# A change to a kernel

A Trainium2 kernel in raw Bass. Each change is traced through the code before it is run; then its result is given, and at the end why.

## The inputs

From the reference program:

~~~python
D_MODEL = 1024
BATCH = 1
SEQ = 512
DEPTH = 2
CTX_LEN = 256
GRID_W = 64
EPS = 1e-6
MLSTM_HEADS = 4
MLSTM_HEAD_DIM = D_MODEL // 8
MLSTM_WIDTH = MLSTM_HEADS * MLSTM_HEAD_DIM
MLSTM_CHUNK = 128
FORGET_BIAS = 4.0
SGU_GROUPS = 4
SGU_WIDTH = D_MODEL // 4
SGU_CHUNK = 128
CONV_WIDTH = D_MODEL // 4
CONV_K = 31
MIX_WIDTH = MLSTM_WIDTH + SGU_WIDTH + CONV_WIDTH
FFN_HIDDEN = int(math.ceil(8 * D_MODEL / 3 / 256)) * 256
Q_OFF = 0
K_OFF = MLSTM_WIDTH
V_OFF = 2 * MLSTM_WIDTH
O_OFF = 3 * MLSTM_WIDTH
GATE_OFF = 4 * MLSTM_WIDTH
SGU_OFF = GATE_OFF + 4 * MLSTM_HEADS
CONV_OFF = SGU_OFF + 2 * SGU_WIDTH
IN_COLS = CONV_OFF + 2 * CONV_WIDTH
HEAD_DIM = 64
PLE_DIM = 256
ROPE_THETA = 10000.0
BLOCK = 128
N_MIXERS = 3
LN_EPS = 1e-5
DEEPNORM_ALPHA = (2 * DEPTH) ** 0.25
DEEPNORM_BETA = (8 * DEPTH) ** -0.25
A_GROUPS = ((128, 1), (512, 4), (2048, 16))
A_HEADS = D_MODEL // HEAD_DIM
A_WIDTH = A_HEADS * HEAD_DIM
A_IN = 3 * len(A_GROUPS) * A_WIDTH + A_WIDTH
def setup_inputs(seed=0):
    out = dict(first_inputs(seed))
    for name, value in second_inputs(seed + 1).items():
        if name != "x":
            out[name + "_2"] = value
    return out
def setup_inputs(seed=0):
    import zlib
    import numpy as np
    out = dict(_drawn_inputs(seed))
    spreads = {}
    factors = {'norm1_g': 6.718,
     'mlstm_g': 21.536,
     'sgu_ln_g': 8.0,
     'sgu_ln_b': 8.0,
     'sgu_b': 8.0,
     'conv_b': 8.0,
     'conv_ln_g': 27.886,
     'conv_ln_b': 30.295,
     'norm2_g': 8.0,
     'final_g': 3.489,
     'b_sinks_2': 21.867}
    for name, (base, spread) in spreads.items():
        noise = np.random.default_rng([zlib.crc32(name.encode()), seed]).standard_normal(out[name].shape)
        drawn = base * np.exp(spread * noise) if base else spread * noise
        out[name] = jnp.asarray(drawn.astype(out[name].dtype))
    for name, factor in factors.items():
        out[name] = (out[name] * factor).astype(out[name].dtype)
    return out
~~~

## The kernel

This version passes the check below. Parts that the changes do not touch are left out, as marked.

~~~python
import numpy as np
import concourse.bass as bass
from concourse import mybir
from contextlib import ExitStack
FP32 = mybir.dt.float32
FP32R = mybir.dt.float32r
ALU = mybir.AluOpType
ACT = mybir.ActivationFunctionType
P = 128
D = 1024
KT = D // P
SEQ, CTX = 512, 256
# ... lines 13 to 39 left out
HP = AH // 2
A_TILES = 10
N_A = DEPTH * LAYER_TILES
N_AOUT = N_A + A_TILES * HP
N_PLE = (N_AOUT + KT, N_AOUT + 2 * KT + 3 + 2 * HP + KT)
N_B = N_PLE[0] + KT
N_BQZ = N_B + 3
# ... lines 47 to 53 stand in the diff
    if n < N_A:
        return not SV_P <= n % LAYER_TILES < U_P and not O_P <= n % LAYER_TILES < N_IN
    if n < N_AOUT:
        return (n - N_A) % A_TILES == 9
    if n < N_B:
        return True
    if n < N_BQZ:
        return False
    if n < N_BOUT:
        return n - N_BQZ in B_Z
# ... lines 64 to 102 left out
PIECES = ((2, 2, 2, 2, 2, 2, 2, 2, 2, 0, 0, 0), (1, 1, 1, 1, 1, 1, 2, 2, 2, 0, 0, 0))
def pieces_per_tile(l):
    return 3 if l == 0 else 2
def tiles_finished(l, t):
    done = lambda u: sum(PIECES[l][0:u]) // pieces_per_tile(l)
    return range(U_P + done(t), U_P + done(t + 1))
# ... lines 109 to 115 left out
def width(l, p=None):
    return T if l == 0 or (p is not None and K_P <= p < Q_P) else SEQ
def ranges(w):
    return [(0, SEQ), (SEQ, T)] if w == T else [(0, SEQ)]
def build_program(nc, xT, cT, cb_d, pc_d, fin_d, srow_d, consts_d, sguw_d, wg_d, wmod_d, win_d, wout_d, wgu_d, wdn_d,
                  b2_d, bmask_d, p_d, wa_d, wao_d, pleg_d, plep_d, wbk_d, wbqz_d, wbo_d, out_d):
    cursor = [nc.sbuf_base + (-nc.sbuf_base) % 64]
    addr_of = {}
    def place(name, shape, dt=FP32, addr=None):
        size = 4
        for s in shape[1:]:
            size *= s
        if addr is None:
            addr = cursor[0]
            cursor[0] += size + (-size) % 32
        assert addr + size <= nc.sbuf_usable_end, (name, addr + size, nc.sbuf_usable_end)
        addr_of[name] = addr
        return nc.alloc_sbuf_tensor_at(name, shape, dt, offset=addr)
    stack = ExitStack()
    with stack:
        def sem(name):
            return stack.enter_context(nc.semaphore(name))
        raw = [place(f"raw{i}", [P, KT * P]) for i in range(RING)]
        w_hi = [place(f"w_hi{i}", [P, KT, P], FP32R) for i in range(2)]
        w_lo = [place(f"w_lo{i}", [P, KT, P], FP32R, addr=addr_of[f"raw{i}"]) for i in range(RING)]
        Z = place("Z", [P, 4, T])
# ... lines 142 to 151 left out
        mskr = place("mskr", [P, 2, P], FP32R, addr=addr_of["mskd"])
# ... lines 153 to 191 left out
        srow = place("srow", [P, N_SROW], addr=addr_of["TH"])
        SVT = place("SVT", [P, NJ, 256], addr=addr_of["qfm"])
        GT = place("GT", [P, 2, T], addr=addr_of["qfm"] + NJ * 256 * 4)
        at = lambda name, i: addr_of[name] + 4 * D * i
        slot = lambda i: work + 4 * D * (i + 1)
        chk = place("chk", [P, 4, P], addr=addr_of["Ks"])
        cz = place("cz", [P, KT, 32], addr=addr_of["YC"] + 16 * D)
        cz2 = place("cz2", [P, KT, 32], addr=addr_of["wgh"])
        modt = {m: place(f"modt{m}", [P, KT, P], addr=a) for m, a in
                [(T_FIRST + 8 * j + i, at("X", i) if i < 6 else addr_of[("Ug", "ST0")[i - 6]]) for j in range(3) for i in range(8)]
                + [(i, at("XL", i) if i < 6 else slot(i - 6)) for i in range(T_FIRST)]
                + [(40 + i, at("kfm", i)) for i in range(6)] + [(46 + i, at("ktm", i)) for i in range(2)]}
        cb = place("cb", [P, 2, D], addr=addr_of["vtm"])
        cprod = place("cprod", [P, D], addr=addr_of["vtm"] + 8 * D)
        modv = {i: place(f"modv{i}", [P, D], addr=addr_of["vtm"] + (4 * i - 4) * D) for i in range(4, 8)}
        cbt = place("cbt", [P, 2, D], addr=addr_of["vtm"] + 20 * D)
        MT = place("MT", [P, T], addr=work)
        SQ = [[place(f"SQ{q}{i}", [P, T], addr=(addr_of["Z"] + i * T * 4, addr_of[f"modv{4 + i}"])[q]) for i in range(2)] for q in range(2)]
        SS = [place(f"SS{q}", [P, T], addr=(addr_of["Z"] + 2 * T * 4, addr_of["cprod"])[q]) for q in range(2)]
        MU = place("MU", [P, T], addr=addr_of["Z"] + 2 * T * 4)
        ri, rf, rb, rm = (place(f"row{i}", [8, T], addr=addr_of["tho"] + i * T * 4) for i in range(4))
        r2 = place("row4", [8, T], addr=addr_of["vtm"])
        RP = place("RP", [P, T], FP32R, addr=addr_of["tho"] + T * 4)
        NUM = [place(f"NUM{e}", [P, HEADS, P + 1], addr=addr_of["YC"] + e * 4 * (HEADS * (P + 1) + 4)) for e in range(2)]
        XF = place("XF", [P, KT, T], addr=addr_of["XH"])
        EP = [place(f"EP{i}", [P, HEADS, P], addr=addr_of["X"] + i * 4 * HEADS * P) for i in range(2 * NJ)]
        grow = place("grow", [16, T], addr=addr_of["Z"] + 3 * T * 4)
        HH = place("HH", [P, 8, T], FP32R, addr=work)
        HL = place("HL", [P, 8, T], FP32R, addr=work + 8 * T * 4)
        PS = stack.enter_context(nc.psum_tensor("PS", [P, 8, 512], FP32))
# ... lines 222 to 244 left out
        s_split = sem("weights_split")
        s_tile = sem("gemm_tile_done")
        s_evac = sem("gemm_tile_evacuated")
        s_used = sem("staged_tile_used")
# ... lines 249 to 268 left out
        s_xl = sem("operand_split")
# ... lines 270 to 275 left out
        s_tre = sem("transposed_evacuated")
# ... lines 277 to 330 left out
        def split_weights(pool, s, dyn=0, k=KT):
# ... lines 332 to 335 left out
            for half in range(2):
# ... lines 337 to 341 left out
                pool.tensor_tensor(lo, src, hi.bitcast(FP32), ALU.subtract).then_inc(s_split, 1)
        def split_lower(pool, s, made, held=None):
# ... lines 344 to 346 left out
            if held is not None:
                pool.wait_ge(s_lnd, held)
            for half in range(2):
# ... lines 350 to 352 left out
                pool.tensor_tensor(w_lo[s % RING][:, ks, :], src, w_hi[s % 2][:, ks, :].bitcast(FP32), ALU.subtract).then_inc(s_split, 1)
        def gemm_step(pe, s, i, rh, rl, w, k):
            hi, lo = w_hi[s % 2][:, i, :], w_lo[s % RING][:, i, :]
            for a, b in ranges(w):
                pe.matmul(acc(s)[:, a:b], hi, rh[:, i, a:b], start=i == 0, stop=False)
                pe.matmul(acc(s)[:, a:b], hi, rl[:, i, a:b], start=False, stop=False)
            for a, b in ranges(w):
                last = pe.matmul(acc(s)[:, a:b], lo, rh[:, i, a:b], start=False, stop=i == k - 1)
            if i == k - 1:
                last.then_inc(s_tile, 1)
        def gemm_tile(pe, s, rh, rl, w, dyn=0, k=KT, ready=None):
            pe.wait_ge(s_split, 2 * s + 1 + 2 * dyn)
            if s >= 2:
                pe.wait_ge(s_evac, s - 1 + dyn)
            for i in range(k):
                if i == k // 2:
                    pe.wait_ge(s_split, 2 * s + 2 + 2 * dyn)
                if ready:
                    ready(i)
                gemm_step(pe, s, i, rh, rl, w, k)
# ... lines 373 to 376 left out
        def first_tiles(pe, s, rh, rl, w, sem, done, k0=0, k1=KT, between=None):
            if k0 == 0:
                pe.wait_ge(s_split, 2 * s + 4)
                if s >= 2:
                    pe.wait_ge(s_evac, s)
            last = KT - 3
            for i in range(k0, min(k1, last)):
                if between:
                    between(i)
                pe.wait_ge(sem, done + i + 1)
                for e in range(2):
                    gemm_step(pe, s + e, i, rh, rl, w, KT)
            if k1 == KT:
                for e in range(2):
                    for i in range(last, KT):
                        pe.wait_ge(sem, done + i + 1)
                        gemm_step(pe, s + e, i, rh, rl, w, KT)
        b2_at = addr_of["tri"]
# ... lines 395 to 400 left out
        bmask = place("bmask", [P, 7 * P], addr=addr_of["B2"])
        KB = place("KB", [P, 2, SEQ], addr=addr_of["B2"] + 7 * P * 4)
        YH2 = place("YH2", [P, KT, SEQ], FP32R)
        YL2 = place("YL2", [P, KT, SEQ], FP32R)
# ... lines 405 to 407 left out
        PB = [place(f"PB{i}", [P, 7, P], addr=addr_of["PT"] + i * 7 * P * 4) for i in range(2)]
        PWL = place("PWL", [P, 2 * KT, P], FP32R, addr=addr_of["PT"])
        PWR = place("PWR", [P, 2 * KT, P], addr=addr_of["PT"])
        PWH = place("PWH", [P, 2 * KT, P], FP32R, addr=addr_of["PT"] + 2 * KT * P * 4)
        ZS = place("ZS", [P, SEQ])
        QS = place("QS", [P, 2, SEQ])
        PL = place("PL", [P, 2, SEQ], FP32R)
        PH = place("PH", [P, 2, SEQ], FP32R, addr=addr_of["QS"])
        smax = place("smax", [P, 2, 4])
        ssum = place("ssum", [P, 2, 4])
        esink = place("esink", [P, 2, 4])
        X2 = place("X2", [P, KT, SEQ], addr=addr_of["XH"])
# ... lines 420 to 425 stand in the diff
        s_bm = sem("mixer_b_mask_loaded")
        s_swp = sem("rope_halves_swapped")
        s_rope = sem("rope_applied")
        s_sc = sem("attention_scores_done")
        s_sm = sem("attention_scores_masked")
        s_ex = sem("attention_exp_made")
        s_pn = sem("attention_probabilities_made")
        s_pt = sem("attention_probabilities_transposed")
        s_pth = sem("attention_probabilities_copied")
        s_pv = sem("attention_values_done")
# ... lines 436 to 448 left out
        K_ROPE = 3 * HP
        V_EVENT = 20 + 3 * HP
        def a_at(e, t):
            return N_A + A_TILES * e + t
# ... lines 453 to 463 left out
        def second_sp(sp, load, tile_of):
            with sp.Fori(0, HP // 2) as i:
                for t in range(2 * A_TILES):
                    load(N_A + t, tile_of(wa_d, 2 * A_TILES * i + t), 2 * A_TILES * i)
            def out_and_ple(l, s, w):
                for u in range(KT):
# ... lines 470 to 473 left out
                    load(s + u, w[u])
                with sp.Fori(0, 2) as i:
                    for u in range(4):
                        load(N_PLE[l] + u, tile_of(pleg_d[l], 4 * i + u), 4 * i)
            out_and_ple(0, N_AOUT, wao_d)
# ... lines 479 to 487 stand in the diff
                sp.dma_start(out_d[:, u], X2[:, u]).then_inc(s_out, 16)
            sp.wait_ge(s_out, 16 * KT)
        def second_pool(pool):
            def out_and_ple(l, s):
                for u in range(2 * KT):
# ... lines 493 to 500 left out
            with pool.Fori(0, HP // 2) as i:
                for t in range(2 * A_TILES):
                    split_weights(pool, N_A + t, 2 * A_TILES * i)
            out_and_ple(0, N_AOUT)
            for t in range(3):
                split_weights(pool, N_B + t)
            for kv in range(2):
                with pool.Fori(0, HP // 4) as i:
                    for u in range(4):
                        split_weights(pool, N_BQZ + 8 * kv + u, 4 * i)
            out_and_ple(1, N_BOUT)
        def second_pe(pe):
            def transpose_v(event, src, strided):
                pe.wait_ge(s_tre, event)
                for j in range(NX):
                    part = src[:, j:SEQ:4] if strided else src[:, j * P:(j + 1) * P]
# ... lines 517 to 524 stand in the diff
                    pe.wait_ge(s_evac, n + 1)
                    transpose_v(20 + 3 * e + g, Z[:, n % 4, 0:SEQ], g > 0)
            def a_scores(e, r):
                qk = QK[e % 2]
                if r == 0:
                    pe.wait_ge(s_rope, 3 * e + 3)
                if NX * e + r:
                    pe.wait_ge(s_sm, 2 * (NX * e + r))
                for b in range(NX):
                    k0 = P * max(b - 1, 0)
                    for h in range(2):
                        hs = slice(64 * h, 64 * h + 64)
                        pe.matmul(PS[32 * b:32 * b + 32, 4 + h, 0:2 * P], qk[hs, 0, P * b + r:P * (b + 1):4], qk[hs, 1, k0:k0 + 2 * P],
# ... lines 538 to 554 left out
            def a_values(e):
                pe.wait_ge(s_pth, a_head(e, NX - 1, 1) + 1)
                pe.wait_ge(s_tre, 20 + 3 * e + 3)
# ... lines 558 to 564 left out
                                      start=r == 0 and g == 1, stop=False, skip_group_check=True)
                out = PS[:, 6, :].rearrange("p (r q) -> p r q", r=4)
                parts = [(0, 0, 0)] + [(b, m, b - 1 + m) for b in range(1, NX) for m in range(2)]
                for b, m, blk in parts:
                    for h in range(2):
                        hs = slice(64 * h, 64 * h + 64)
# ... lines 571 to 576 stand in the diff
                pe.wait_ge(s_rope, K_ROPE + 1 + e + 1)
                pe.wait_ge(s_sm, b_head(e, 0))
                if e:
                    pe.wait_ge(s_ao, HP + e - 1)
                kv = e // (HP // 2)
                for b in range(NX):
                    for h in range(2):
                        hs = slice(64 * h, 64 * h + 64)
                        last = pe.matmul(b_scores(h, b), QB[hs, e % 2, b * P:(b + 1) * P], KB[hs, kv, max(b - 1, 0) * P:(b + 1) * P],
# ... lines 586 to 595 left out
            def b_values(e):
# ... lines 597 to 599 left out
                if e == 0:
                    pe.wait_ge(s_tre, V_EVENT + 1)
# ... lines 602 to 608 left out
                last.then_inc(s_pv, 1)
            def out_steps(s, u, done, k0, k1):
                hi, lo = (XH2, XL2) if s == N_BOUT else (YH2, YL2)
                if k0 == 0:
                    pe.wait_ge(s_split, 2 * (s + u) + 2)
                    pe.wait_ge(s_evac, s + u - 1)
# ... lines 615 to 623 stand in the diff
            def p_tile(l, u):
                if u == 0:
                    pe.wait_ge(s_pl, l + 1)
                pe.wait_ge(s_pwl, KT * l + u + 1)
                if u == 5:
                    pe.wait_ge(s_rstd, roots_before(5) + l + 1)
                if u >= 6:
                    pe.wait_ge(s_used, used(N_PLE[l] + u - 6))
                for i in range(2):
# ... lines 633 to 635 left out
                    pe.matmul(out, hi, PL[:, i, :], start=False, stop=False)
# ... lines 637 to 646 left out
            def ple(l):
                p_tile(l, 3)
                p_tile(l, 4)
                first_tiles(pe, N_PLE[l], XH2, XL2, SEQ, s_xl, KT * (5 + 2 * l))
                for u in range(2, KT):
                    if u in (2, 4, 5):
                        p_tile(l, (5, None, 6, 7)[u - 2])
                    gemm_tile(pe, N_PLE[l] + u, XH2, XL2, SEQ)
            first_tiles(pe, N_A, XH2, XL2, SEQ, s_xl, KT * 4)
            for t in range(2, 8):
                a_tile(0, t)
            a_values_transposed(0, 0)
# ... lines 659 to 696 stand in the diff
                    b_all_scores(e + 1)
# ... lines 698 to 721 stand in the diff
            def z_tile(n):
                tile(n)
                act.activation(TH[:, 0:SEQ], acc(n)[:, 0:SEQ], ACT.Tanh, scale=0.5).then_inc(s_evac, 1)
            def a_tile(e, t):
                if e >= HP:
                    return
                if t < 3:
                    if e:
                        act.wait_ge(s_tr, 20 + 3 * (e - 1) + t + 1)
                    elif t == 0:
                        act.wait_ge(s_tre, 20)
                        act.wait_ge(s_used, used(N_A - 1))
                elif t == 3:
                    act.wait_ge(s_used, used(a_at(e, 0) - 1))
                else:
                    act.wait_ge(s_rope, 3 * e + t // 2 - 1)
                if t == 9:
                    z_tile(a_at(e, t))
                else:
                    tile(a_at(e, t)).then_inc(s_evac, 1)
            def a_swap(e, g):
                if e < HP:
                    n = a_at(e, 2 * g)
                    swap(2, Z[:, n % 4:n % 4 + 2, 0:SEQ], n + 2, 3 * e + g)
            def a_value_copy(e, g):
                if e < HP:
# ... lines 748 to 750 left out
                    act.activation(VT[:, g].rearrange("p j d -> p (j d)"), PS[:, 7, :], ACT.Copy).then_inc(s_tre, 1)
# ... lines 752 to 759 left out
                    if e and r == 0:
                        act.wait_ge(s_pv, e)
                    act.activation(PT[:, h, r].rearrange("p m q -> p (m q)"), PS[:, 1 + 2 * h, :], ACT.Copy).then_inc(s_pth, 1)
            def upper(e, first):
                act.wait_ge(s_ao, first + e + 1)
# ... lines 765 to 788 stand in the diff
                    act.wait_ge(s_sm, b_head(e, h) + 1)
                    m = smax[:, h]
                    for b in range(NX):
                        s = SM[h][:, b_span(b)]
                        act.activation(s, s, ACT.Exp, bias=m[:, b:b + 1], accum_out=ssum[:, h, b:b + 1])
# ... lines 794 to 811 left out
            def eight(s, l):
                act.wait_ge(s_used, used(s - 1))
                for u in range(KT):
# ... lines 815 to 821 left out
                    act.activation(Z[:, n % 4, 0:SEQ], acc(n)[:, 0:SEQ], ACT.Identity).then_inc(s_evac, 1)
# ... lines 823 to 825 left out
            def split_x(k):
                act.wait_ge(s_xn, KT * 4 + k + 1)
                act.activation(XH2[:, k], X2[:, k], ACT.Copy).then_inc(s_xh, 1)
            def split_b(k):
                act.wait_ge(s_used, used(N_PLE[0] + k))
                act.activation(YH2[:, k], X2[:, k], ACT.Copy).then_inc(s_xh, 1)
            def layer_norm(l):
# ... lines 833 to 842 left out
                def biased(k):
                    act.wait_ge(s_xl, KT * (5 + 2 * l) + k + 1)
                    act.activation(X2[:, k], X2[:, k], ACT.Identity, bias=lnp[:, l, 1, k:k + 1]).then_inc(s_xb, 1)
                for k in range(KT):
                    act.wait_ge(s_xn, KT * (5 + l) + k + 1)
                    act.activation(XH2[:, k], X2[:, k], ACT.Identity, bias=lnp[:, l, 1, k:k + 1]).then_inc(s_xh, 1)
# ... lines 849 to 851 left out
            def ple(l):
                for u in range(KT):
# ... lines 854 to 858 left out
                    act.activation(Z[:, n % 4, 0:SEQ], acc(n)[:, 0:SEQ], ACT.Tanh, scale=0.5).then_inc(s_evac, 1)
# ... lines 860 to 869 left out
            act.wait_ge(s_xl, KT * 5)
            masks = b2_d[:, 0:4 * 768].rearrange("p (r s) -> p r s", r=4)
            for b in range(NX):
                rows, k0 = slice(32 * b, 32 * b + 32), P * max(b - 1, 0)
                act.dma_start(amask[rows, :, 0:2 * P], masks[rows, :, k0:k0 + 2 * P]).then_inc(s_b2, 16)
            act.dma_start(amask[:, :, 2 * P:4 * P], masks[:, :, SEQ:768]).then_inc(s_b2, 16)
            act.dma_start(B2[:, 4 * SEQ:], b2_d[:, 4 * 768:]).then_inc(s_b2, 16)
            for t in range(8):
                a_tile(0, t)
# ... lines 879 to 881 left out
            a_tile(0, 8)
            a_value_copy(0, 1)
            a_tile(0, 9)
            for e in range(HP):
                a_exp(e, 0)
                a_tile(e + 1, 0)
                a_value_copy(e, 2)
                a_copies(e, 0)
                for r in range(1, NX):
                    a_exp(e, r)
# ... lines 892 to 925 stand in the diff
        def second_dve(dve, link, linked_loop):
            def lower(q, k):
# ... lines 928 to 936 stand in the diff
                cut = lambda v: v if split is None else v.rearrange("p k (q r) -> p k r q", r=split)
                dve.tensor_tensor(out, cut(x), cut(xs), ALU.add).then_inc(s_rope, 1)
            def a_rope(e, g):
                if e < HP:
                    if e >= 2:
                        dve.wait_ge(s_sc, NX * (e - 1))
                    slot = a_at(e, 2 * g) % 4
                    out = QK[e % 2][:, 2 * g:2 * g + 2]
                    if g:
                        rope(Z[:, slot:slot + 2, 0:SEQ], 2, 64 * (3 * e + g + 1), out.rearrange("p k (r q) -> p k r q", r=4), 4)
                    else:
                        rope(Z[:, slot:slot + 2, 0:SEQ], 2, 64 * (3 * e + g + 1), out)
# ... lines 949 to 963 left out
            def gated_lower(e, first):
                dve.wait_ge(s_yh, 16 + first + e + 1)
                hi, lo = (XH2, XL2) if first else (YH2, YL2)
                dve.tensor_tensor(lo[:, e], ZS[:], hi[:, e].bitcast(FP32), ALU.subtract).then_inc(s_y, 1)
            def z_gate(n, done):
                dve.wait_ge(s_evac, n + 1)
                dve.wait_ge(s_y, 16 + done)
                dve.scalar_tensor_tensor(out=ZS[:], in0=TH[:, 0:SEQ], scalar=1.0, in1=Z[:, n % 4, 0:SEQ],
                                         op0=ALU.add, op1=ALU.mult).then_inc(s_used, 1)
                dve.wait_ge(s_used, used(n))
            def b_rope(e):
# ... lines 975 to 981 stand in the diff
                    dve.wait_ge(s_sc, A_STEPS + e + 1)
                    dve.wait_ge(s_pt, c - 1)
                    dve.tensor_tensor(word[:, 1 + h:2 + h], ones[:, 0:1], ones[:, 0:1], ALU.mult)
                    m = smax[:, h]
                    for b in range(NX):
# ... lines 987 to 999 left out
            def eight(s, l):
                dve.memset(TH[:, 0:SEQ], 0.0).then_inc(s_lacc, 1)
                for u in range(KT):
                    if u == 4:
                        dve.wait_ge(s_ph, l + 1)
                        dve.tensor_tensor(PL[:], Praw[:], PH[:].bitcast(FP32), ALU.subtract).then_inc(s_pl, 1)
                    dve.wait_ge(s_evac, s + u + 1)
# ... lines 1007 to 1012 left out
            def layer_norm(l):
# ... lines 1014 to 1020 left out
                def biased_lower(k):
                    dve.wait_ge(s_xh, KT * (5 + 2 * l) + k + 1)
                    dve.scalar_tensor_tensor(out=XL2[:, k], in0=X2[:, k], scalar=lnp[:, l, 1, k:k + 1], in1=XH2[:, k].bitcast(FP32),
                                             op0=ALU.add, op1=ALU.subtract).then_inc(s_xl, 1)
# ... lines 1025 to 1029 left out
            def ple(l):
                dve.wait_ge(s_xb, KT * (l + 1))
                for u in range(KT):
                    n = N_PLE[l] + u
                    g = Z[:, n % 4, 0:SEQ]
                    dve.wait_ge(s_evac, n + 1)
# ... lines 1036 to 1045 left out
                upper(k)
                lower(4, k - 1)
            lower(4, KT - 1)
            dve.wait_ge(s_b2, 96)
            for g in range(3):
                a_rope(0, g)
# ... lines 1052 to 1062 stand in the diff
                                         op0=ALU.mult, op1=ALU.mult).then_inc(s_ao, 1)
                gated_lower(e, 0)
            eight(N_AOUT, 0)
            layer_norm(0)
            ple(0)
# ... lines 1068 to 1091 stand in the diff
        block = stack.enter_context(nc.Block())
        @block.sync
        def _(sp):
            sp.dma_start(cact[:], cT).then_inc(s_c, 16)
            sp.dma_start(ident[:], consts_d[:, 0:P]).then_inc(s_id, 16)
            for k in range(KT):
# ... lines 1098 to 1102 left out
            def load(s, src, dyn=0, cols=KT * P):
                if s >= RING:
                    sp.wait_ge(s_tile, s - RING + 1 + dyn)
                sp.dma_start(raw[s % RING][:, 0:cols], src).then_inc(s_raw[s % RING], 16)
            def tile_of(w, i):
                return w[bass.ds(i, 1)].rearrange("a p n -> (a p) n")
            for l in range(DEPTH):
                n0 = l * LAYER_TILES
                if l:
                    for p in range(RING):
                        load(n0 + p, win_d[l, IN_ORDER[p]])
                    sp.wait_ge(s_tile, n0)
                    sp.wait_ge(s_used, used(n0 - 1))
                else:
                    for m in range(KT, 2 * KT):
                        mod_chunk(m, s_modw[m])
                    load(n0, win_d[l, IN_ORDER[0]])
                    for m in range(KT):
                        mod_chunk(m, s_modw[m])
                    load(n0 + 1, win_d[l, IN_ORDER[1]])
# ... lines 1123 to 1130 left out
                for p in range(RING if l else 2, N_IN):
                    if l == 0 and p == 3:
                        sp.wait_ge(s_mod, 1)
                    if l == 0 and p in CHUNKS_AT:
                        b = CHUNKS_AT.index(p)
# ... lines 1136 to 1138 left out
                    load(n0 + p, win_d[l, IN_ORDER[p]])
                for u in range(KT):
                    load(n0 + N_IN + u, wout_d[l, u])
# ... lines 1142 to 1146 left out
                for p, (h0, hn) in enumerate(PARTS):
                    s = part_start(l, p)
                    with sp.Fori(0, 2 * hn // 4) as i:
                        for u in range(4):
                            load(s + u, tile_of(wgu_d[l], 4 * i + 2 * h0 + u), 4 * i)
                    with sp.Fori(0, 2) as i:
                        for u in range(4):
                            load(s + 2 * hn + u, tile_of(wdn_d[l, :, :, h0 * P:(h0 + hn) * P], 4 * i + u), 4 * i, hn * P)
            second_sp(sp, load, tile_of)
# ... lines 1156 to 1184 left out
        def _(pe):
# ... lines 1186 to 1211 left out
            def chunk_columns(evacuated, bank, col, half):
                pe.wait_ge(s_mge, evacuated)
# ... lines 1214 to 1217 left out
            def transpose_tile(l, e, src, nj):
                pe.wait_ge(s_tre, 10 * l + e)
# ... lines 1220 to 1222 left out
            def k_transposed(l, h):
                pe.wait_ge(s_evac, l * LAYER_TILES + K_P + h + 1)
                transpose_tile(l, (0, 1, 3, 5)[h], kfm[:, h], NJ)
            def v_transposed(l, h):
                pe.wait_ge(s_evac, l * LAYER_TILES + V_P + h + 1)
# ... lines 1228 to 1263 left out
            def gate_rows(l):
                pe.wait_ge(s_btm, l + 1)
                pe.wait_ge(s_evac, l * LAYER_TILES + 2)
# ... lines 1267 to 1314 left out
            def tile_part(l, p, part, k0, k1):
# ... lines 1316 to 1318 left out
                if k0 == 0:
                    if part == 0:
                        pe.wait_ge(s_split, 2 * n + 1)
                        pe.wait_ge(s_evac, n - 1)
                    else:
                        pe.wait_ge(s_evac, n)
                for i in range(k0, k1):
                    if part == 0 and i == KT // 2:
                        pe.wait_ge(s_split, 2 * n + 2)
                    last = three(out, w_hi[n % 2][:, i, :], w_lo[n % RING][:, i, :], i, a, b, i == 0)
                if k1 == KT and part == (width(l, p) == T):
# ... lines 1330 to 1337 left out
            def first_pair(l):
                n = l * LAYER_TILES
                pe.wait_ge(s_split, 2 * n + 4)
                if n:
                    pe.wait_ge(s_evac, n)
                for i in range(KT):
                    pe.wait_ge(s_xl, 2 * KT * l + i + 1)
# ... lines 1345 to 1351 left out
            def in_projection(l):
# ... lines 1353 to 1429 left out
                pe.wait_ge(s_tre, 10 * (l + 1))
# ... lines 1431 to 1448 left out
            def scores(l, t):
                d, j = mlstm_steps(l)[t][0:2]
                js = slice(j * P, (j + 1) * P)
                if outputs_before(l, t) == outputs_before(l, 0):
                    pe.wait_ge(s_e, outputs_before(l + 1, 0))
                    pe.wait_ge(s_evac, l * LAYER_TILES + U_P)
# ... lines 1455 to 1512 left out
            def mlstm(l):
# ... lines 1514 to 1528 left out
                def out_steps(k0, k1):
                    first_tiles(pe, l * LAYER_TILES + N_IN, XH, XL, width(l), s_y, KT * l, k0, k1)
                out_steps(0, 2)
                for i in range(2):
                    h_transposed(l, i)
                out_steps(2, 3)
                for i in range(2, len(gate_order(l))):
                    h_transposed(l, i)
                out_steps(3, KT)
            pe.wait_ge(s_one, 3)
            pe.wait_ge(s_id, 16)
            for l in range(DEPTH):
# ... lines 1541 to 1556 left out
                for u in range(2, KT):
                    gemm_tile(pe, n0 + N_IN + u, XH, XL, width(l))
                norm(2 * l + 1, width(l))
                for p, (h0, hn) in enumerate(PARTS):
                    s = part_start(l, p)
                    if p == 0:
                        first_tiles(pe, s, XH, XL, width(l), s_xl, KT * (2 * l + 1))
                    if p == 0:
                        for u in (2, 3):
                            gemm_tile(pe, s + u, XH, XL, width(l))
                    with pe.Fori(p == 0, 2 * hn // 4) as i:
                        for u in range(4):
                            gemm_tile(pe, s + u, XH, XL, width(l), 4 * i)
                    def hidden_ready(k):
                        pe.wait_ge(s_used, used(s + 2 * k + 1))
                    with pe.Fori(0, 2) as i:
                        for u in range(4):
                            gemm_tile(pe, s + 2 * hn + u, HH, HL, width(l), 4 * i, hn, hidden_ready if u == 0 else None)
# ... lines 1575 to 1577 left out
        def _(act):
# ... lines 1579 to 1588 left out
            def norm(q, l, w):
# ... lines 1590 to 1606 left out
                act.wait_ge(s_xl, KT * (q + 1))
            def load_mod(l, slot, m):
                act.dma_start(modv[4 + slot][:], m).then_inc(s_mvw[4 + slot], 16)
# ... lines 1610 to 1617 left out
            def evacuate(s, out, func=ACT.Identity, bias=0.0, scale=1.0, w=T, dyn=0, need=None, signal=True):
                act.wait_ge(s_tile, s + 1 + dyn)
                if need is not None:
                    act.wait_ge(s_used, need)
                ins = act.activation(out, acc(s)[:, 0:w], func, bias=bias, scale=scale)
                return ins.then_inc(s_evac, 1) if signal else ins
            def residual_tiles(s0, l, gate, dyn, w, u, q=None):
                s = s0 + u
                if u == KT - 1:
                    roots()
                    act.wait_ge(s_acc, sums_before(q) + KT - 2)
                    for n, (a, b) in enumerate(ranges(w)):
                        if n < len(ranges(w)) - 1:
                            act.wait_ge(s_res, q)
                        else:
                            act.wait_ge(s_evac, s + 1)
# ... lines 1634 to 1640 left out
                last.then_inc(s_evac, 1)
                if q is not None:
# ... lines 1643 to 1659 left out
            for l in range(DEPTH):
# ... lines 1661 to 1665 left out
                def in_tile(p, out, func=ACT.Identity, scale=1.0):
# ... lines 1667 to 1672 left out
                    last.then_inc(s_evac, 1)
# ... lines 1674 to 1685 left out
                def transposed_copy(e, out, nj=NJ):
                    act.wait_ge(s_tr, 10 * l + e + 1)
                    act.activation(out, banks(6, 8)[:, 0:nj * P].rearrange("p (j c) -> p j c", c=P), ACT.Copy).then_inc(s_tre, 1)
# ... lines 1689 to 1698 left out
                def weights(i):
# ... lines 1700 to 1707 left out
                    out = weights_of(l, mlstm_steps(l).index(steps[i]))
# ... lines 1709 to 1782 left out
                def weighted_keys(t):
                    d, j = steps[t][0:2]
                    c = updates_before(l, t)
                    if t == 0:
                        act.wait_ge(s_tre, 10 * (l + 1))
# ... lines 1788 to 1889 left out
                for p, (h0, hn) in enumerate(PARTS):
                    s = part_start(l, p)
                    def hidden(i, m):
                        for e in range(2):
# ... lines 1894 to 1900 left out
                            act.activation(TH[:, 0:w], acc(n)[:, 0:w], ACT.Tanh, scale=0.5).then_inc(s_evac, 1)
# ... lines 1902 to 1905 left out
                        if m is not None:
# ... lines 1907 to 1930 left out
        def _(dve):
# ... lines 1932 to 1949 left out
            def norm(q, l, w):
# ... lines 1951 to 1954 left out
                def scaled(k):
                    if k >= 4:
                        dve.wait_ge(s_xl, KT * q + k - 3)
# ... lines 1958 to 1963 left out
                def lower(k):
# ... lines 1965 to 1968 left out
                    last.then_inc(s_xl, 1)
# ... lines 1970 to 1991 left out
            def mod_read(a, b, bank, done, col=0):
                dve.wait_ge(s_modd, done)
# ... lines 1994 to 2030 left out
            def add_residual(s0, u, dyn, w, q=None):
                s = s0 + u
                dve.wait_ge(s_evac, s + 1 + dyn)
# ... lines 2034 to 2036 left out
                if q is not None:
# ... lines 2038 to 2040 left out
            def add_last_residual(s, l, gate, w, q):
                u = KT - 1
                dve.wait_ge(s_tile, s + 1)
                for n, (a, b) in enumerate(ranges(w)):
                    last = dve.scalar_tensor_tensor(out=X[:, u, a:b], in0=acc(s)[:, a:b], scalar=mods[l][:, gate + u, n:n + 1], in1=X[:, u, a:b],
                                                    op0=ALU.mult, op1=ALU.add)
                    last.then_inc(s_res if n < len(ranges(w)) - 1 else s_evac, 1)
# ... lines 2048 to 2061 left out
            for l in range(DEPTH):
# ... lines 2063 to 2091 left out
                def gated_linear(f):
                    dve.wait_ge(s_evac, n0 + 2 * f + 2)
# ... lines 2094 to 2097 left out
                def gelu_argument(i):
                    p = SV_P + i if i < 2 else U_P + i - 2
                    dve.wait_ge(s_evac, n0 + p + 1)
# ... lines 2101 to 2145 left out
                for r, xs, xc in ((ri, PS[0:8, 3, :], PS[0:8, 4, 0:CTX]), (rf, PS[0:8, 5, :], PS[0:8, 4, CTX:2 * CTX]),
                                  (rb, PS[0:8, 6, :], PS[0:8, 7, 0:CTX])):
                    dve.tensor_copy(r[:, ss], xs)
# ... lines 2149 to 2184 left out
                dve.wait_ge(s_tre, 10 * l + 5)
# ... lines 2186 to 2329 left out
                dve.wait_ge(s_evac, n0 + N_IN)
# ... lines 2331 to 2354 left out
                for p, (h0, hn) in enumerate(PARTS):
                    s = part_start(l, p)
                    def hidden(i, link_in):
                        if more:
                            mod_tiles(l + 1, mod_first(p), 4 * i, 4, mod_first(p) // 4 + 1, link_in)
                        for e in range(2):
# ... lines 2361 to 2363 left out
                            dve.wait_ge(s_evac, n + 2 + 4 * i)
# ... lines 2365 to 2372 left out
                    if q is not None:
                        link(dve.memset(SS[1][:, 0:w], 0.0))
                    if q is None:
# ... lines 2376 to 2394 left out
def kernel(**inputs):
# ... lines 2396 to 2459 left out
    rope = np.stack([np.tile(cos, (4, 1)), np.concatenate([-sin, sin, -sin, sin])], axis=1)
# ... lines 2461 to 2474 left out
    arrays["b2"] = np.concatenate([am.reshape(P, -1), rope.reshape(P, -1), lnp, sink], axis=1)
# ... lines 2476 to 2486 left out
~~~

## The check

Each version is built for the chip and then run in the instruction-level simulator with its race detector on. The run must end, and the outputs must be finite and agree with the reference within bounds. A version can fail by a data race, a semaphore race, a deadlock, NaN or inf, wrong values, a read of memory that it has not written, or a refusal by the build. The simulator fills memory that was never written with NaN and refuses most reads of bytes that still belong to an earlier tile.

## Change 1, to the kernel above

~~~diff
--- before.py
+++ after.py
@@ -47,7 +47,7 @@
 N_BOUT = N_BQZ + 2 * HP
 N_ALL = N_PLE[1] + KT
 V_BANK = (1, 3, 4, 5, 7, 6, 1, 3)
-B_Q, B_Z = (0, 1, 3, 5, 7, 9, 11, 13), (2, 4, 6, 8, 10, 12, 14, 15)
+B_Q, B_V, B_Z = (-1, 1, 2, 4, 6, 8, 10, 12), 0, (3, 5, 7, 9, 11, 13, 14, 15)
 def part_start(l, p):
     return l * LAYER_TILES + N_IN + KT + sum(2 * PARTS[q][1] + KT for q in range(p))
 def staged(n):
@@ -420,6 +420,7 @@
         XH2 = place("XH2", [P, KT, SEQ], FP32R, addr=addr_of["XH"] + KT * SEQ * 4)
         XL2 = place("XL2", [P, KT, SEQ], FP32R, addr=addr_of["XH"] + 2 * KT * SEQ * 4)
         QK = [place(f"QK{i}", [P, 6, SEQ], addr=addr_of["X"] + i * 6 * SEQ * 4) for i in range(2)]
+        QP = place("QP", [P, 1, SEQ], addr=addr_of["PL"])
         QB = place("QB", [P, 2, SEQ], addr=addr_of["X"] + 4 * SEQ * 4)
         Praw = place("Praw", [P, 2, SEQ], addr=addr_of["X"])
         s_b2 = sem("second_block_constants_loaded")
@@ -479,9 +480,9 @@
             sp.wait_ge(s_sm, 2 * A_STEPS)
             sp.dma_start(bmask[:], bmask_d).then_inc(s_bm, 16)
             for t in range(3):
-                load(N_B + t, wbk_d[t])
+                load(N_B + t, wbk_d[t] if t < 2 else wbqz_d[0])
             for u in range(2 * HP):
-                load(N_BQZ + u, wbqz_d[2 * B_Q.index(u) if u in B_Q else 2 * B_Z.index(u) + 1])
+                load(N_BQZ + u, wbk_d[2] if u == B_V else wbqz_d[2 * B_Q.index(u) if u in B_Q else 2 * B_Z.index(u) + 1])
             out_and_ple(1, N_BOUT, wbo_d)
             for u in range(KT):
                 sp.wait_ge(s_used, used(N_PLE[1] + u))
@@ -517,8 +518,15 @@
                     last = pe.transpose(PS[:, 7, j * P:(j + 1) * P], part, ident[:])
                 last.then_inc(s_tr, 1)
             def a_tile(e, t):
-                if e < HP:
+                if e < HP and (e, t) != (HP - 1, A_TILES - 1):
                     gemm_tile(pe, a_at(e, t), XH2, XL2, SEQ)
+            def last_gate_steps(k0, k1):
+                n = a_at(HP - 1, A_TILES - 1)
+                if k0 == 0:
+                    pe.wait_ge(s_split, 2 * n + 2)
+                    pe.wait_ge(s_evac, n - 1)
+                for k in range(k0, k1):
+                    gemm_step(pe, n, k, XH2, XL2, SEQ, KT)
             def a_values_transposed(e, g):
                 if e < HP:
                     n = a_at(e, 6 + g)
@@ -571,6 +579,15 @@
                         last = pe.matmul(out[hs, :, 32 * b:32 * b + 32], VT[:, 0, blk, hs], PT[:, h, :, m, 32 * b:32 * b + 32],
                                          start=False, stop=(b, m) == (NX - 1, 1), skip_group_check=True)
                 last.then_inc(s_pv, 1)
+            def b_keys(u, k0, k1):
+                n = N_B + u
+                if k0 == 0 and u:
+                    pe.wait_ge(s_evac, n - 1)
+                for k in range(k0, k1):
+                    if k % 4 == 0:
+                        pe.wait_ge(s_split, 2 * n + 1 + k // 4)
+                    pe.wait_ge(s_xl, KT * 6 + k + 1)
+                    gemm_step(pe, n, k, YH2, YL2, SEQ, KT)
             def b_tile(u):
                 gemm_tile(pe, N_BQZ + u, YH2, YL2, SEQ)
             def b_all_scores(e):
@@ -615,9 +632,7 @@
                 for k in range(k0, k1):
                     pe.wait_ge(s_y, done + k + 1)
                     gemm_step(pe, s + u, k, hi, lo, SEQ, KT)
-            def out_tiles(s, done):
-                for u in range(2):
-                    out_steps(s, u, done, KT - 1, KT)
+            def out_tiles(s):
                 hi, lo = (XH2, XL2) if s == N_BOUT else (YH2, YL2)
                 for u in range(2, KT):
                     gemm_tile(pe, s + u, hi, lo, SEQ)
@@ -659,38 +674,47 @@
             a_tile(0, 8)
             a_values_transposed(0, 1)
             a_tile(0, 9)
-            a_fill = ((0, 0, 4), (0, 4, 7), (1, 0, 4), (1, 4, 7))
             for e in range(HP):
                 a_scores(e, 0)
                 a_tile(e + 1, 0)
                 a_values_transposed(e, 2)
                 if e == HP - 1:
-                    out_steps(N_AOUT, a_fill[0][0], KT * 2, *a_fill[0][1:])
+                    last_gate_steps(0, 4)
                 a_transposes(e, 0)
                 for r in range(1, NX):
                     a_scores(e, r)
                     a_tile(e + 1, 2 * r - 1)
                     a_tile(e + 1, 2 * r)
-                    if e == HP - 1:
-                        out_steps(N_AOUT, a_fill[r][0], KT * 2, *a_fill[r][1:])
+                    if e == HP - 1 and r == 1:
+                        last_gate_steps(4, KT)
+                    elif e == HP - 1:
+                        out_steps(N_AOUT, 0, KT * 2, 4 * r - 8, 4 * r - 4 - r // 3)
                     a_transposes(e, r)
                 a_tile(e + 1, 7)
+                if e == HP - 1:
+                    out_steps(N_AOUT, 1, KT * 2, 0, 2)
                 a_values(e)
                 a_values_transposed(e + 1, 0)
                 a_tile(e + 1, 8)
                 a_values_transposed(e + 1, 1)
                 a_tile(e + 1, 9)
-            out_tiles(N_AOUT, KT * 2)
+            out_steps(N_AOUT, 1, KT * 2, 2, 6)
+            out_steps(N_AOUT, 0, KT * 2, 7, KT)
+            out_steps(N_AOUT, 1, KT * 2, 6, KT)
+            out_tiles(N_AOUT)
             layer_norm(0)
             ple(0)
-            first_tiles(pe, N_B, YH2, YL2, SEQ, s_xl, KT * 6)
-            gemm_tile(pe, N_B + 2, YH2, YL2, SEQ)
-            pe.wait_ge(s_evac, N_B + 3)
-            transpose_v(V_EVENT, Z[:, (N_B + 2) % 4, 0:SEQ], False)
+            b_keys(0, 0, 7)
+            b_keys(1, 0, 4)
+            b_keys(0, 7, KT)
+            b_keys(1, 4, KT)
             b_tile(B_Q[0])
+            b_tile(B_V)
+            pe.wait_ge(s_evac, N_BQZ + B_V + 1)
+            transpose_v(V_EVENT, Z[:, (N_BQZ + B_V) % 4, 0:SEQ], False)
             b_tile(B_Q[1])
             b_all_scores(0)
-            b_tile(B_Z[0])
+            b_tile(B_Q[2])
             for e in range(HP):
                 b_transposes(e, 0)
                 if e + 1 < HP:
@@ -698,24 +722,31 @@
                 else:
                     out_steps(N_BOUT, 0, KT * 3, 0, 6)
                 b_transposes(e, 1)
-                if e + 2 < HP:
-                    b_tile(B_Q[e + 2])
-                if e == HP - 1:
+                if e < 6:
+                    b_tile(B_Z[e])
+                elif e == 6:
+                    b_tile(B_Z[7])
+                else:
                     out_steps(N_BOUT, 0, KT * 3, 6, 7)
-                    out_steps(N_BOUT, 1, KT * 3, 0, 7)
+                    out_steps(N_BOUT, 1, KT * 3, 0, 2)
                 b_values(e)
-                if e + 1 < HP:
-                    b_tile(B_Z[e + 1])
-            out_tiles(N_BOUT, KT * 3)
+                if e + 3 < HP:
+                    b_tile(B_Q[e + 3])
+                elif e == 5:
+                    b_tile(B_Z[6])
+            out_steps(N_BOUT, 1, KT * 3, 2, 6)
+            out_steps(N_BOUT, 0, KT * 3, 7, KT)
+            out_steps(N_BOUT, 1, KT * 3, 6, KT)
+            out_tiles(N_BOUT)
             layer_norm(1)
             ple(1)
         def second_act(act, link, roots, rstd, evacuate):
-            def swap(k, src, evacuated, ropes):
+            def swap(k, src, evacuated, ropes, out=QS):
                 act.wait_ge(s_evac, evacuated)
                 if ropes:
                     act.wait_ge(s_rope, ropes)
                 for q in range(4):
-                    act.dma_start(QS[32 * (q ^ 1):32 * (q ^ 1) + 32, 0:k], src[32 * q:32 * q + 32]).then_inc(s_swp, 16)
+                    act.dma_start(out[32 * (q ^ 1):32 * (q ^ 1) + 32, 0:k], src[32 * q:32 * q + 32]).then_inc(s_swp, 16)
             def tile(n):
                 act.wait_ge(s_tile, n + 1)
                 return act.activation(Z[:, n % 4, 0:SEQ], acc(n)[:, 0:SEQ], ACT.Identity)
@@ -765,24 +796,25 @@
                 act.activation((XH2 if first else YH2)[:, e], ZS[:], ACT.Copy).then_inc(s_yh, 1)
             def b_query(e):
                 n = N_BQZ + B_Q[e]
-                if e < 2:
+                if e in (1, 2):
                     act.wait_ge(s_rope, K_ROPE + 1)
-                elif e == 2:
+                elif e == 3:
                     act.wait_ge(s_tr, V_EVENT + 1)
-                else:
+                elif e:
                     act.wait_ge(s_rope, K_ROPE + e)
                 tile(n).then_inc(s_evac, 1)
-                swap(1, Z[:, n % 4:n % 4 + 1, 0:SEQ], n + 1, K_ROPE + 1 + e)
+                if e:
+                    swap(1, Z[:, n % 4:n % 4 + 1, 0:SEQ], n + 1, K_ROPE + 1 + e)
+                else:
+                    swap(1, Z[:, n % 4:n % 4 + 1, 0:SEQ], n + 1, 0, QP)
             def b_gate(e):
                 n = N_BQZ + B_Z[e]
                 if e:
                     act.wait_ge(s_used, used(N_BQZ + B_Z[e - 1]))
-                if e == 0:
-                    act.wait_ge(s_rope, K_ROPE + 1)
-                elif e == 1:
-                    act.wait_ge(s_rope, K_ROPE + 2)
-                elif e == HP - 1:
-                    act.wait_ge(s_rope, K_ROPE + 1 + HP - 1)
+                if e < 2:
+                    act.wait_ge(s_rope, K_ROPE + 2 + e)
+                elif e == 6:
+                    act.wait_ge(s_rope, K_ROPE + 2 + 6)
                 z_tile(n)
             def b_exp(e):
                 for h in range(2):
@@ -892,34 +924,43 @@
                     a_tile(e + 1, 2 * r - 1)
                     a_swap(e + 1, r - 1)
                     a_tile(e + 1, 2 * r)
+                    if e == HP - 1 and r == 1:
+                        a_tile(e, 9)
                     a_copies(e, r)
                 a_tile(e + 1, 7)
                 upper(e, 0)
                 a_value_copy(e + 1, 0)
                 a_tile(e + 1, 8)
                 a_value_copy(e + 1, 1)
-                a_tile(e + 1, 9)
+                if e + 1 < HP - 1:
+                    a_tile(e + 1, 9)
             eight(N_AOUT, 0)
             layer_norm(0)
             ple(0)
             act.wait_ge(s_xl, KT * 7)
             act.wait_ge(s_bm, 16)
-            for t in range(3):
+            for t in range(2):
                 tile(N_B + t).then_inc(s_evac, 1)
-                if t == 1:
-                    swap(2, Z[:, N_B % 4:N_B % 4 + 2, 0:SEQ], N_B + 2, 0)
+            swap(2, Z[:, N_B % 4:N_B % 4 + 2, 0:SEQ], N_B + 2, 0)
             b_query(0)
+            tile(N_BQZ + B_V).then_inc(s_evac, 1)
             b_query(1)
             b_exp(0)
+            b_query(2)
             for e in range(HP):
                 b_copies(e, 0)
-                b_gate(e)
                 b_copies(e, 1)
                 if e + 1 < HP:
                     b_exp(e + 1)
-                if e + 2 < HP:
-                    b_query(e + 2)
+                if e < 6:
+                    b_gate(e)
+                elif e == 6:
+                    b_gate(7)
                 upper(e, HP)
+                if e + 3 < HP:
+                    b_query(e + 3)
+                elif e == 5:
+                    b_gate(6)
             eight(N_BOUT, 1)
             layer_norm(1)
             ple(1)
@@ -928,9 +969,9 @@
                 hi, lo = (YH2, YL2) if q == 6 else (XH2, XL2)
                 dve.wait_ge(s_xh, KT * q + k + 1)
                 dve.tensor_tensor(lo[:, k], X2[:, k], hi[:, k].bitcast(FP32), ALU.subtract).then_inc(s_xl, 1)
-            def rope(x, k, swaps, out, split=None):
+            def rope(x, k, swaps, out, split=None, swapped=QS):
                 dve.wait_ge(s_swp, swaps)
-                xs = QS[:, 0:k]
+                xs = swapped[:, 0:k]
                 cos, sin = (ropet[:, i:i + 1].to_broadcast([P, k, SEQ]) for i in range(2))
                 dve.tensor_tensor(x, x, cos, ALU.mult)
                 link(dve.tensor_tensor(xs, xs, sin, ALU.mult))
@@ -975,7 +1016,7 @@
                 if e >= 2:
                     dve.wait_ge(s_sc, A_STEPS + e - 1)
                 slot = (N_BQZ + B_Q[e]) % 4
-                rope(Z[:, slot:slot + 1, 0:SEQ], 1, 64 * (K_ROPE + 1 + e + 1), QB[:, e % 2:e % 2 + 1])
+                rope(Z[:, slot:slot + 1, 0:SEQ], 1, 64 * (K_ROPE + 1 + e + 1), QB[:, e % 2:e % 2 + 1], swapped=QS if e else QP)
             def b_mask(e):
                 for h in range(2):
                     c = b_head(e, h)
@@ -1052,11 +1093,14 @@
             for e in range(HP):
                 a_mask(e, 0)
                 a_normalise(e, 0)
-                z_gate(a_at(e, 9), e)
+                if e < HP - 1:
+                    z_gate(a_at(e, 9), e)
                 for r in range(1, NX):
                     a_mask(e, r)
                     a_normalise(e, r)
                     a_rope(e + 1, r - 1)
+                    if e == HP - 1 and r == 2:
+                        z_gate(a_at(e, 9), e)
                 dve.wait_ge(s_pv, e + 1)
                 z = ZS[:].rearrange("p (q r) -> p q r", r=4)
                 dve.scalar_tensor_tensor(out=z, in0=PS[:, 6, :].rearrange("p (r q) -> p q r", r=4), scalar=0.5, in1=z,
@@ -1068,24 +1112,24 @@
             lower(6, KT - 1)
             dve.wait_ge(s_bm, 16)
             rope(Z[:, N_B % 4:N_B % 4 + 2, 0:SEQ], 2, 64 * (K_ROPE + 1), KB[:])
+            b_rope(0)
             dve.wait_ge(s_tr, V_EVENT + 1)
             dve.tensor_copy(VT[:, 0].rearrange("p j d -> p (j d)"), PS[:, 7, :]).then_inc(s_tre, 1)
-            b_rope(0)
             b_mask(0)
             b_rope(1)
             b_normalise(0)
             for e in range(HP):
                 if e + 1 < HP:
                     b_mask(e + 1)
-                z_gate(N_BQZ + B_Z[e], HP + e)
+                if e + 2 < HP:
+                    b_rope(e + 2)
                 if e + 1 < HP:
                     b_normalise(e + 1)
+                z_gate(N_BQZ + B_Z[e], HP + e)
                 dve.wait_ge(s_pv, HP + e + 1)
                 dve.scalar_tensor_tensor(out=ZS[:], in0=PS[:, 4, :], scalar=0.5, in1=ZS[:],
                                          op0=ALU.mult, op1=ALU.mult).then_inc(s_ao, 1)
                 gated_lower(e, HP)
-                if e + 2 < HP:
-                    b_rope(e + 2)
             eight(N_BOUT, 1)
             layer_norm(1)
             ple(1)
~~~

### Trace

1. Hunks in order.
 - Constants: `B_Q` becomes `(-1, 1, 2, 4, ...)`, `B_V = 0`, `B_Z = (3, 5, ..., 13, 14, 15)`; this touches `staged`, `used` and the Z slots.
 - `QP` is placed over `PL`.
 - Loads: `N_B + 2` takes `wbqz_d[0]`, and `N_BQZ + 0` takes `wbk_d[2]`.
 - PE: `last_gate_steps`, `b_keys`, and `out_steps` in new pieces; `out_tiles` loses its first loop. The A and B orders change.
 - ACT: `swap` gets an `out`. `b_query`, `b_gate` and the order of tiles change; `s_rope`, `s_swp` and `s_evac` are touched.
 - DVE: `rope` gets `swapped`, `b_rope(0)` reads `QP`, and the `VT` copy, `z_gate` and `b_rope` move.

2. Tile numbering. `B_Q[0] = -1` gives N_BQZ-1 = N_B+2, which the load fills with `wbqz_d[0]`. The other members of `B_Q` (1, 2, 4, 6, 8, 10, 12), `B_V` (0) and `B_Z` (3, 5, 7, 9, 11, 13, 14, 15) cover 0..15 once each. The query at -1 is below N_BQZ, where `staged` returns False, so no gate is counted for it. Gate tile numbers rise with e, so `s_used` rises in step with `used(n)`.

3. PE order for B is N_B, N_B+1, N_B+2, then u=0, 1, 2. At e=0 it is 3, then 4; at e=3 it is 9, then 10. At e=5 it is 13, then 14, and at e=6 it is 15. ACT runs `tile` twice, `b_query(0)`, the V tile, `b_query(1)`, `b_query(2)`, then gate 3, query 4, up to gate 13, gate 14 and gate 15. Both orders are the same, so counts of `s_evac` match.

4. Z slots, with b = N_B % 4. Keys take b and b+1, Q0 takes b+2 and V takes b+3. Q1 takes b and Q2 takes b+1: `if e in (1, 2)` waits K_ROPE+1 = 25, the rope of the keys. Gate 0 (u=3) takes b+2 from Q0 and waits K_ROPE+2 = 26, which is right. Gate 1 (u=5) takes b from Q1 and waits 27. Q3 takes b+3 from V and waits `V_EVENT + 1` on `s_tr`. Q4 (u=6) takes b+1 from Q2 and waits K_ROPE+4 = 28, where ropes K, 0, 1, 2 are done. Gate 6 (u=14) takes b+1 from Q6 and waits K_ROPE+8 = 32. The other gates reuse a gate's slot, which the `used` wait covers. The slots close.

5. The end of A, e=7. `a_tile` skips (7, 9); `last_gate_steps` does k 0..3 after `a_scores(7, 0)` and 4..7 at r=1, with both split halves waited at the start. ACT evacuates it at r=1, and DVE's `z_gate` runs at r=2. `out_steps(N_AOUT, 0)` takes 0..4 at r=2 and 4..7 at r=3 (4*3-4-1 = 7), then 7..8. Tile 1 takes 0..2, 2..6 and 6..8. Only k=7 needs `s_y` 24, which the last gated value supplies, and it comes after `a_values(7)`. No cycle is seen, and each k appears once. In B, k=0..7 are again covered once per tile.

6. Does B block? PE's scores of e=1 need `s_rope` 27. DVE reaches `b_rope(1)` after `b_mask(0)`, whose scores need only 26. `b_query(2)` needs 27 for its swap and 25 for its tile, both before DVE's next need of ACT. `b_query(3)` needs 28 for its swap, and DVE makes `b_rope(2)` after `b_mask(1)`, before `z_gate(0)`. Scores of e=7 need `s_ao` 14, made at e=5. No deadlock is found.

7. `b_keys(0, 0, 7)` has `if k0 == 0 and u`, so u=0 makes no wait on `s_evac`. `gemm_tile(N_B-1)` waited only for N_B-2, while a two-bank `acc` would need N_B-1. Whether `s_xl` ≥ 8*6+1 implies that evacuation depends on where ACT issues `split_b(0)` relative to its tanh tiles, and on `acc`; both are left out. This stays an open risk of a PSUM race.

8. `QP` over `PL`. PE reads `PL` in `p_tile(0, ...)`, all before the gemm of N_B+2. The swap waits `s_evac` ≥ N_B+3, so those reads are finished. `PL` for l=1 is written by DVE in `eight(N_BOUT, 1)`, after `b_rope(0)`. Size is half of `PL`. The storage closes.

9. The semaphore of the swaps. `swap` issues four DMAs, each with `.then_inc(s_swp, 16)`, 64 in all. DVE's key rope waits `64 * (K_ROPE + 1)` = 64*25 = 1600. Before the key swap the counter is 64*24 = 1536. Key swap: `swap(2, Z[:, N_B % 4:...], N_B + 2, 0)`, which brings it to 1600 when complete. Q0 swap is now `swap(1, ..., n + 1, 0, QP)`. With `ropes` 0, `if ropes:` skips the wait. The removed call passed K_ROPE+1+0 = 25 and so waited for the key rope, which itself waited for 1600.

10. Does anything else hold the Q0 swap behind the key DMAs? Between them ACT runs `tile(n)`, which waits `s_tile` N_B+3. PE's `gemm_tile(N_B+2)` waits `s_split` and `s_evac` N_B+1, neither of them a key-swap completion. The swap's `s_evac` N_B+3 is ACT's own increment. DVE produces nothing that ACT waits for here: the first `s_rope` wait is in `b_query(1)`, after the Q0 swap. So eight DMAs on `s_swp` can be in flight.

11. Does issue order on the ACT queue save the wait? The Trainium skill's DMA page says that completion is not FIFO per issuing engine. It also says that two DMAs in flight sharing one semaphore can satisfy the earlier one's wait from the later one's early increments. For instance, 63 of the key DMAs' 64 increments and one early Q0 increment from another engine can give 1536+64 = 1600 while part of `QS` has not landed. `rope` then reads `swapped[:, 0:k]` from `QS` and multiplies it in place. A separate destination `QP` protects the bytes of Q0 but not this count.

12. Is such overlap present elsewhere? `a_swap` passes 3e+g, so every later A swap waits for all previous ropes. `b_query(1)` waits K_ROPE+2 = 26, reached only after `b_rope(0)` saw 64*26 = 1664, the full total of both. Only the wait for 1600 is ambiguous. The wait of `b_rope(0)` for 1664 needs all increments and is sound.

13. `VT` copy after `b_rope(0)`: PE's transpose waits `s_evac` of V, and DVE then waits `s_tr`. `a_values(7)` read VT long before. This closes.

14. Weighing: the wait at 1600 can be met by increments of two unordered swaps on every schedule the code permits, and no printed line orders them. It ranks above the undecided evacuation wait in step 7. The stale read of `QS` is its consequence. The forecast is a semaphore race on `s_swp` at the key rope.

Verdict before the run: it fails with a semaphore race (chance of passing: 14 in 100).

### Result

The version failed with a data race.

~~~text
PsumBankConflict: PSUM bank conflict (core 0): PE WRITE(PS) and the earlier Activation READ(PS) both use PSUM bank 0, partitions 0-31, and nothing orders them: the earlier instruction is Activation instruction #1344 and engine PE is only synchronized with Activation instructions through #1342.
Prior Instruction I-19025 : ACT Activation wait:S[staged_tile_used]>=183 out=[dt.float32@Z_59_set+1536:[[3072, 128], [1, 512]]] in=[dt.float32@PS_set:[[4096, 128], [1, 512]], 0, 0.5, 0] func=ActivationFunctionType.Tanh  update:S[gemm_tile_evacuated]++1
Current Instruction I-14575 :  PE Matmult wait:S[operand_split]>=49 out=[dt.float32@PS_set:[[4096, 128], [1, 512]]] in=[dt.float32r@YH2_207_set:[[4096, 128], [1, 512]], dt.float32r@w_hi0_53_set:[[1024, 128], [1, 128]]] start_tensor_calc=True stop_tensor_calc=False tile_size=(128, 128) tile_position=(0, 0) 
~~~

## Trying a fix

Step 7: `if k0 == 0 and u` leaves PE's first key matmul (operand_split 49) unordered with Activation #1344, likely tile N_B-2's tanh, on bank 0. It must wait for n-1. Also mended: steps 9 to 11's s_swp overlap, and scores possibly overtaking the moved VT copy.

~~~diff
--- before.py
+++ after.py
@@ -582,5 +582,5 @@
             def b_keys(u, k0, k1):
                 n = N_B + u
-                if k0 == 0 and u:
+                if k0 == 0:
                     pe.wait_ge(s_evac, n - 1)
                 for k in range(k0, k1):
@@ -714,4 +714,5 @@
             transpose_v(V_EVENT, Z[:, (N_BQZ + B_V) % 4, 0:SEQ], False)
             b_tile(B_Q[1])
+            pe.wait_ge(s_tre, V_EVENT + 1)
             b_all_scores(0)
             b_tile(B_Q[2])
@@ -807,4 +808,5 @@
                     swap(1, Z[:, n % 4:n % 4 + 1, 0:SEQ], n + 1, K_ROPE + 1 + e)
                 else:
+                    act.wait_ge(s_swp, 64 * (K_ROPE + 1))
                     swap(1, Z[:, n % 4:n % 4 + 1, 0:SEQ], n + 1, 0, QP)
             def b_gate(e):
~~~

The wait for N_B-1 covers tile N_B-2 before its bank is rewritten. The wait for 1600 puts Q0's swap increments behind the keys' without waiting for their rope. The V_EVENT+1 wait restores the order that s_rope 26 gave while the VT copy came first. None of these producers needs the waiting instruction, so no cycle appears. The left-out bank maps and waits remain the main risk. Chance of passing: 80 in 100.

The patched version passed the check.

The pass confirms that `if k0 == 0:` closes the reported conflict, and the program was not run on a chip. The other two waits were never tested alone. The one on `s_swp` mends an unordered count and gives up overlap between the key and first query swaps; `QP` still avoids the wait for the key rope. The one on `s_tre` guesses that left-out score code uses bank 7, and may be unneeded.

## Why change 1 failed

The rule is that TensorE may not write a PSUM bank and quadrant while ScalarE reads it. It comes from the simulator's check, and the Trainium skill's PSUM page agrees: the pair raises `PSUM_COLLISION` and the reader can get wrong data.

Before the change, `first_tiles(pe, N_B, ...)` and its `pe.wait_ge(s_evac, s)` protected the bank. A chip can be harmed if ACT lags by a whole tile (not run).

The trace in hindsight. Step 7 saw that the evacuation was unwaited, then left it open, citing omitted lines. The place of `split_b(0)` among ACT's tanh tiles is indeed not printed, but `pe.wait_ge(s_evac, s - 1 + dyn)` in `gemm_tile` shows that tile s reuses the bank of s-2. `split_b` waits only on `used(N_PLE[0] + k)` before its copy, and the removed `first_tiles` held the missing wait.

Step 14 ranked the swap count first, although `b_keys(0, 0, 7)` precedes the Q0 tile on PE. Its "on every schedule" is also too strong: where the key swap lands before the Q0 swap is issued, the wait for 1600 is met by the right increments. The fault in steps 9 to 11 is real by the DMA page but was not reached in the first run. In the patched version the Q0 swap is issued after `s_swp` has reached `64 * (K_ROPE + 1)`, so its increments come after all those that the key rope counts.

Step 13 closed too soon. With the `VT` copy after `b_rope(0)`, `s_rope` no longer tells PE that `PS[:, 7, :]` has been read. Whether scores touch that bank is not printed.

To carry over. When a change replaces a helper such as `first_tiles` with split steps, list each wait the helper made and, for every tile index, find its substitute or an order that already covers it. A guard like `and u` must leave tile 0 ordered after the last reader of its PSUM bank.
